# A change to a kernel

A Trainium2 kernel in Tile. Each change is traced through the code before it is run; then its result is given, and at the end why.

## The inputs

From the reference program:

~~~python
D_MODEL = 1024
BATCH = 1
SEQ = 256
DEPTH = 2
CTX_LEN = 256
GRID_W = 64
HEAD_DIM = 64
BRANCH_W = D_MODEL // 2
N_BRANCH = 4
NA_HEADS = BRANCH_W // HEAD_DIM
NA_WIN_H = 8
NA_WIN_W = 16
ROPE_THETA = 10000.0
ROPE_AXIS_DIM = HEAD_DIM // 2
ROPE_FREQS = ROPE_AXIS_DIM // 2
FNET_GROUPS = 4
FNET_GROUP_W = BRANCH_W // FNET_GROUPS
GMLP_CHUNK = 128
GMLP_GROUPS = 8
GMLP_GROUP_W = BRANCH_W // GMLP_GROUPS
HGRN_HEADS = 8
HGRN_DK = BRANCH_W // HGRN_HEADS
HGRN_DV = BRANCH_W // HGRN_HEADS
HGRN_CHUNK = 64
EPS = 1e-6
F_FLOOR = 1e-30
NEG_INF = -1e30
F32 = jnp.float32
IN_NAMES = ('a_q', 'a_k', 'a_v', 'a_g', 'b_x', 'b_g', 'c_u', 'c_v', 'c_g',
            'd_q', 'd_f_fwd', 'd_f_bwd', 'd_i', 'd_g', 'gate_0', 'gate_1', 'gate_2', 'gate_3')
IN_SIZES = (BRANCH_W,) * 14 + (D_MODEL,) * N_BRANCH
IN_W = 14 * BRANCH_W + N_BRANCH * D_MODEL
kernel_name = 'hybrid_gated_branch_flow_block'
_drawn_inputs = setup_inputs
def setup_inputs(seed: int = 0) -> dict:
    key = jax.random.key(seed)
    ks = jax.random.split(key, 18)
    def nrm(k, shape, scale):
        return jax.random.normal(k, shape, F32) * scale
    return {
        'x': nrm(ks[0], (BATCH, SEQ, D_MODEL), 1.0),
        'c': nrm(ks[1], (BATCH, D_MODEL), 1.0),
        'ctx': nrm(ks[2], (BATCH, CTX_LEN, D_MODEL), 1.0),
        'c_ctx': nrm(ks[3], (D_MODEL,), 1.0),
        'w_ada': nrm(ks[4], (DEPTH, D_MODEL, 3 * D_MODEL), D_MODEL ** -0.5),
        'b_ada': nrm(ks[5], (DEPTH, 3 * D_MODEL), 0.02),
        'g_pre': 1.0 + nrm(ks[6], (DEPTH, D_MODEL), 0.02),
        'g_post': 1.0 + nrm(ks[7], (DEPTH, D_MODEL), 0.02),
        'w_in': nrm(ks[8], (DEPTH, D_MODEL, IN_W), D_MODEL ** -0.5),
        'na_rpb': nrm(ks[9], (DEPTH, NA_HEADS, 2 * NA_WIN_H - 1, 2 * NA_WIN_W - 1), 0.5),
        'fnet_w': nrm(ks[10], (DEPTH, FNET_GROUPS, FNET_GROUP_W, FNET_GROUP_W), FNET_GROUP_W ** -0.5),
        'gmlp_norm_g': 1.0 + nrm(ks[11], (DEPTH, BRANCH_W), 0.02),
        'gmlp_ws': nrm(ks[12], (DEPTH, GMLP_GROUPS, GMLP_CHUNK, GMLP_CHUNK), GMLP_CHUNK ** -0.5),
        'gmlp_bs': 1.0 + nrm(ks[13], (DEPTH, GMLP_GROUPS, GMLP_CHUNK), 0.02),
        'hgrn_lb_logits': nrm(ks[14], (DEPTH, 2, BRANCH_W), 0.5),
        'hgrn_norm_g': 1.0 + nrm(ks[15], (DEPTH, BRANCH_W), 0.02),
        'w_branch': nrm(ks[16], (DEPTH, N_BRANCH, BRANCH_W, D_MODEL), BRANCH_W ** -0.5),
        'w_out': nrm(ks[17], (DEPTH, D_MODEL, D_MODEL), D_MODEL ** -0.5),
    }
def setup_inputs(seed=0):
    import zlib
    import numpy as np
    out = dict(_drawn_inputs(seed))
    spreads = {}
    factors = {'g_post': 3.794,
     'gmlp_norm_g': 22.497,
     'gmlp_bs': 22.401,
     'hgrn_norm_g': 29.742,
     'na_rpb': 8.0}
    for name, (base, spread) in spreads.items():
        noise = np.random.default_rng([zlib.crc32(name.encode()), seed]).standard_normal(out[name].shape)
        drawn = base * np.exp(spread * noise) if base else spread * noise
        out[name] = jnp.asarray(drawn.astype(out[name].dtype))
    for name, factor in factors.items():
        out[name] = (out[name] * factor).astype(out[name].dtype)
    return out
~~~

## The kernel

This version passes the check below. Parts that the changes do not touch are left out, as marked.

~~~python
import heapq
from contextlib import ExitStack
import numpy as np
import concourse.bass as bass
import concourse.tile as tile
from concourse import mybir
from concourse._compat import with_exitstack
F32 = mybir.dt.float32
F32R = mybir.dt.float32r
BF16 = mybir.dt.bfloat16
I32 = mybir.dt.int32
U8 = mybir.dt.uint8
AF = mybir.ActivationFunctionType
ALU = mybir.AluOpType
AX = mybir.AxisListType
D = 1024
NK = 8
EPS = 1e-6
NLEV = 6
NSLOT = 18
NAMES = ['a_q', 'a_k', 'a_v', 'a_g', 'b_x', 'b_g', 'c_u', 'c_v', 'c_g', 'd_q', 'd_f_fwd', 'd_f_bwd', 'd_i', 'd_g']
TGROUPS = ['a_v', 'c_v', 'd_i']
MGROUPS = [n for n in NAMES if n not in TGROUPS]
def V(ap, off, dims):
    part = list(ap.ap)[0]
    return bass.AP(tensor=ap.tensor, offset=ap.offset + off, ap=[list(part)] + [list(d) for d in dims])
# ... lines 27 to 33 left out
        self.ready = 0.0
# ... lines 35 to 44 left out
        self.ready = max(self.ready, self.pe)
    def transpose(self, out, in_, identity):
        self.nc.tensor.transpose(out, in_, identity)
        self.pe += 0.11
        self.ready = max(self.ready, self.pe)
# ... lines 50 to 67 left out
            c.ready = t
        return call
class Order:
    LAG = 0.3
    def __init__(self, clock, dma, prepare):
# ... lines 73 to 80 stand in the diff
        self.n += 1
    def step(self):
        t, _, name, gen = heapq.heappop(self.heap)
        c = self.c
        c.pe = max(c.pe, t)
        c.ready = t
        try:
            next(gen)
        except StopIteration:
            self.open.discard(name)
            return
        heapq.heappush(self.heap, (c.ready + self.LAG, self.n, name, gen))
        self.n += 1
# ... lines 94 to 97 left out
    def need(self, *names):
# ... lines 99 to 102 left out
    def load(self):
        moved = True
        while moved:
            moved = False
            while self.units and len(self.raw) < 3:
                u = self.units.pop(0)
                self.raw.append((u, self.dma(u)))
            for i, (u, r) in enumerate(self.raw):
# ... lines 111 to 117 stand in the diff
                    del self.raw[i]
                    moved = True
                    break
    def take(self, key):
        while key not in self.ready:
            before = len(self.raw), len(self.units)
            self.load()
            assert key in self.ready or (len(self.raw), len(self.units)) != before, key
        return self.ready.pop(key)
    def release(self, kind="w"):
        self.flight[kind] -= 1
    def run(self, tasks):
        for t in tasks:
            self.c.ready = self.c.pe
            for what in t:
                if what is not None:
                    self.need(*what)
                self.c.ready = self.c.pe
                self.tick()
@with_exitstack
def block(ctx: ExitStack, tc: tile.TileContext, a: dict, out: bass.AP):
    nc = tc.nc
    pool = lambda name, bufs, **kw: ctx.enter_context(tc.tile_pool(name=name, bufs=bufs, **kw))
    cst = pool("cst", 1)
    res = pool("res", 1)
    wp = pool("wp", 4)
    slot = pool("slot", NSLOT)
    hs = pool("hs", 1)
    t2k = pool("t2k", 3)
    sml = pool("sml", 4)
# ... lines 148 to 151 left out
    ck = Clock(nc)
    mm, transpose = ck.matmul, ck.transpose
    act, dve, gps = Eng(ck, nc.scalar, "act"), Eng(ck, nc.vector, "dve"), Eng(ck, nc.gpsimd, "pool")
    def ps_big(name):
        return pp.tile([128, 512], F32, name=name, tag="pp")
    def ps_sm(name):
        return psm.tile([128, 512], F32, name=name, tag="sm")
    def ps_hg(name):
        return phg.tile([128, 512], F32, name=name, tag="hg")
    def big(shape, name, dt=F32):
        return slot.tile(shape, dt, name=name, tag="slot")
    def bigs(n, width, name, dt=F32):
        per = 1024 // width
        tiles = {}
        def at(i):
            if i // per not in tiles:
                tiles[i // per] = big([128, min(per, n), width], f"{name}_{i // per}", dt)
            return tiles[i // per][:, i % per, :]
        return at
    def const(key, shape, dt=F32):
        t = cst.tile(shape, dt, name="c_" + key)
        nc.sync.dma_start(t, a[key])
        return t
# ... lines 175 to 181 left out
        for _ in range(3):
# ... lines 183 to 188 left out
    def split(hi, lo, x):
        act.activation(hi, x, AF.Copy)
        dve.tensor_tensor(out=lo, in0=x, in1=hi.bitcast(F32), op=ALU.subtract)
# ... lines 192 to 194 left out
        raw = wp.tile([128, n], F32, name=u["key"], tag="raw", bufs=3)
        nc.sync.dma_start(raw, u["src"])
        return raw
    def prepare(u, raw):
        if u["kind"] == "v":
            for s in u["streams"]:
                junk = t2k.tile([128, 1024], BF16, name=u["key"] + "j", tag="t2k")
                dve.scalar_tensor_tensor(out=junk, in0=raw, scalar=1.0, in1=cBox[0](s), op0=ALU.mult, op1=ALU.mult,
# ... lines 203 to 210 stand in the diff
    def unit(key, src, kind="w", **kw):
        od.units.append(dict(key=key, src=src.rearrange("p k c -> p (k c)"), kind=kind, **kw))
        return key
    hhi = res.tile([128, NK, 512], F32R, name="hhi")
    hlo = res.tile([128, NK, 512], F32R, name="hlo")
    def proj(ps, w, cols):
        hi, lo = w
        for k in range(NK):
            s = slice(k * 128, k * 128 + 128)
            mm(ps, lhsT=hi[:, s], rhs=hlo[:, k, cols], start=k == 0, stop=False)
            mm(ps, lhsT=lo[:, s], rhs=hhi[:, k, cols], start=False, stop=False)
            mm(ps, lhsT=hi[:, s], rhs=hhi[:, k, cols], start=False, stop=k == NK - 1)
            if k < NK - 1:
                yield
    def tok_product(ps, ws, hi_of, lo_of):
        for k in range(NK):
            hi, lo = ws[k // 4]
            s = slice(k % 4 * 256, k % 4 * 256 + 256)
            mm(ps, lhsT=lo_of(k), rhs=hi[:, s], start=k == 0, stop=False)
            mm(ps, lhsT=hi_of(k), rhs=lo[:, s], start=False, stop=False)
            mm(ps, lhsT=hi_of(k), rhs=hi[:, s], start=False, stop=k == NK - 1)
            if k % 2 and k < NK - 1:
                yield
    scA = cst.tile([128, 2, 8], F32, name="scA")
    shB = cst.tile([128, 2, 8], F32, name="shB")
    def set_mod(l, sh, sc):
        for s in range(2):
            dve.tensor_tensor(out=shB[:, s, :], in0=sh[:, :, s], in1=bada[:, l, 0:8], op=ALU.add)
            dve.tensor_tensor(out=scA[:, s, :], in0=sc[:, :, s], in1=bada[:, l, 8:16], op=ALU.add)
            dve.scalar_tensor_tensor(out=scA[:, s, :], in0=scA[:, s, :], scalar=1.0, in1=gpre[:, l, :],
                                     op0=ALU.add, op1=ALU.mult)
    def cond_rows():
        cB = bigs(2, D, "cB")
        for s in range(2):
            nc.sync.dma_start(cB(s), a["crow"][:, s, :].to_broadcast([128, D]))
            sg = big([128, D], "cBs")
# ... lines 247 to 347 stand in the diff
    biast = [cst.tile([128, 512], F32, name=f"biast{i}") for i in range(2)]
    for t in biast:
        gps.memset(t[:, 256:512], 0.0)
    lb1 = cst.tile([128, 8], F32, name="lb1")
    om1 = cst.tile([128, 8], F32, name="om1")
    gts = [cst.tile([128, 8, 2], F32, name=f"gt{l}") for l in range(2)]
    mod1 = cst.tile([128, 16, 2], F32, name="mod1")
    swap = [i ^ 16 for i in range(32)]
    def lower_bounds(lbl):
# ... lines 357 to 364 left out
        dve.reciprocal(lbt, lbt)
        for i in range(2):
            dve.tensor_tensor(out=le[:, i, :], in0=le[:, i, :], in1=lbt, op=ALU.mult)
        dve.tensor_tensor(out=lb1, in0=le[:, 0, :], in1=le[:, 1, :], op=ALU.add)
# ... lines 369 to 375 stand in the diff
        ns = nw // 2
        allc = slice(0, nQ)
        tasks = []
        hp = [slice(0, 64), slice(64, 128)]
        def munit(name, m):
            return unit(f"w{l}{name}{m}", a["win"][l, MGROUPS.index(name) * 4 + m])
        def task(f):
            tasks.append(f())
        def sig(ps, name):
            sg = t2k.tile([128, nQ], F32, name=name + "sg", tag="sg", bufs=2)
# ... lines 386 to 391 stand in the diff
                yield from proj(ps, w, cols)
                od.release()
                done(ps)
            task(f)
        hst = [{} for _ in range(4)]
        I = bigs(4, 512, f"I{l}")
        yDf = bigs(4, nQ, f"yD{l}")
        def gate_done(m, d, cols):
            def done(ps):
# ... lines 401 to 428 left out
            def done(ps):
                sg = sig(ps, f"dg{l}{m}")
                if L0:
                    gs, Sd = (t2k.tile([128, nQ], F32, name=f"{x}{l}{m}", tag=x, bufs=1) for x in ("gs", "Sd"))
                else:
                    both = big([128, 2, nQ], f"gs{l}{m}")
                    gs, Sd = both[:, 0, :], both[:, 1, :]
                hst[m]["Sd"] = Sd.rearrange("p (a b) -> p a b", b=64)
                dve.scalar_tensor_tensor(out=gs, in0=ps, scalar=hng[:, l, m:m + 1], in1=sg, op0=ALU.mult, op1=ALU.mult)
                hst[m]["gs"] = gs
                od.spawn(f"D{l}.{m}", hgrn(m, **hst[m]))
            return done
        def hgrn_query(m):
            simple(munit('d_q', m), f"q{l}{m}", query_done(m))
            simple(munit('d_g', m), f"dg{l}{m}", dgate_done(m))
        def hgrn_proj(m):
            for d, name in enumerate(('d_f_fwd', 'd_f_bwd')):
                simple(munit(name, m), f"z{name}{l}{m}", gate_done(m, d, slice(0, 512)), slice(0, 512))
            hgrn_query(m)
# ... lines 448 to 461 left out
        def hgrn(m, F, K, Q, qk, gs, Sd):
# ... lines 463 to 524 left out
            kt = t2k.tile([128, 4, 128], F32, name=n_ + "kt", tag="t2k")
# ... lines 526 to 534 left out
            for i in range(2):
                dve.tensor_copy(V(s0[hp[i]], i * 64, [[128, 2], [1, 64]]), V(sps[hp[i]], i * 64, [[128, 2], [1, 64]]))
            yield
            ops = ps_hg(n_ + "o")[:, 0:nQ]
# ... lines 539 to 546 stand in the diff
            osq = t2k.tile([128, nQ], F32, name=n_ + "osq", tag="t2k")
            act.activation(osq, ops, AF.Square)
            ready = ck.ready
            dve.tensor_tensor(out=gs, in0=ops, in1=gs, op=ALU.mult)
# ... lines 551 to 565 left out
        def new_y(name):
            return bigs(4, nQ, f"yh{name}{l}", F32R), bigs(4, nQ, f"yl{name}{l}", F32R)
        def rope(src, dst, name):
            sh = t2k.tile([128, 256], F32, name=name + "sh", tag="t1k", bufs=3)
            dve.stream_shuffle(sh, src, swap)
            dve.tensor_tensor(out=sh, in0=sh, in1=sinT, op=ALU.mult)
            dve.tensor_tensor(out=dst, in0=src, in1=cosT, op=ALU.mult)
            dve.tensor_tensor(out=dst, in0=dst, in1=sh, op=ALU.add)
        def attention(m, qkt, Vt, ag, y2):
# ... lines 575 to 581 stand in the diff
                Pq = []
                for qt in range(2):
                    c = slice(qt * 128, qt * 128 + 128)
                    bt = biast[qt]
# ... lines 586 to 589 left out
                    P = t2k.tile([128, 512], F32, name=n_ + "P", tag="P", bufs=2)
# ... lines 591 to 597 left out
                for P, nm in Pq:
                    sm = sml.tile([128, 1], F32, name=n_ + "sm", tag="smx")
                    act.activation(P, P, AF.Exp, bias=nm, accum_out=sm)
                    dve.reciprocal(sm, sm)
# ... lines 602 to 607 stand in the diff
                        for qt in range(2):
                            kt = 2 * kp + b
                            transpose(ps[:, b * 256 + qt * 128:b * 256 + qt * 128 + 128],
                                      Pq[qt][0][:, kt * 128:kt * 128 + 128], eye)
                    o = PT[:, 2 * kp:2 * kp + 2, :].rearrange("p a b -> p (a b)")
                    if kp:
                        act.activation(o, ps, AF.Copy)
# ... lines 615 to 626 stand in the diff
                        mm(ps[:, qt * 256:qt * 256 + 256], lhsT=q[hp[i], c], rhs=k[hp[i], 256:512], start=True, stop=True)
                    nm = sml.tile([128, 2], F32, name=n_ + "cnm", tag="cnm")
                    sm = sml.tile([128, 2], F32, name=n_ + "csm", tag="csm")
                    dve.tensor_reduce(out=nm, in_=ps.rearrange("p (a b) -> p a b", a=2), axis=AX.X, op=ALU.max, negate=True)
                    P = t2k.tile([128, 512], F32, name=n_ + "cP", tag="P", bufs=2)
                    for qt in range(2):
                        c = slice(qt * 256, qt * 256 + 256)
                        act.activation(P[:, c], ps[:, c], AF.Exp, bias=nm[:, qt:qt + 1], accum_out=sm[:, qt:qt + 1])
                    dve.reciprocal(sm, sm)
                    for qt in range(2):
# ... lines 637 to 666 stand in the diff
                    yield (f"A{l}.{m - 2}",)
                    QK = big([128, 1024], f"QK{l}{m}")
                    q, k = QK[:, 0:nQ], QK[:, 512:1024]
                    QR = t2k.tile([128, 512], F32, name=f"QR{l}{m}", tag="QR", bufs=2)
# ... lines 671 to 679 left out
                    ps = ps_big(f"ak{l}{m}")
                    yield from proj(ps, w, slice(0, 512))
                    od.release()
                    act.activation(k, ps, AF.Copy)
# ... lines 684 to 690 stand in the diff
            for i in range(2):
                mm(aps[:, i * 128:i * 128 + 128], lhsT=dftc[:, i * 128:i * 128 + 128], rhs=wf[:, g, :], start=True, stop=True)
            ab = t2k.tile([128, 256], F32, name=n_ + "ab", tag="t1k", bufs=3)
            dve.tensor_copy(ab, aps[:, 0:256])
# ... lines 695 to 745 left out
        def gmlp_tasks():
# ... lines 747 to 756 left out
                    sq = t2k.tile([128, 512], F32, name=f"vsq{l}", tag="t2k")
# ... lines 758 to 765 left out
            for m in range(4):
                kg, ku = munit('c_g', m), munit('c_u', m)
                def f(m=m, kg=kg, ku=ku):
# ... lines 769 to 790 left out
                    od.release()
                    dve.tensor_tensor(out=y, in0=ps, in1=y, op=ALU.mult)
                    split(y2[0](m), y2[1](m), y)
                task(f)
# ... lines 795 to 802 stand in the diff
                kg = unit("w" + n_, a["win"][l, 44 + r * 8 + m])
                if m % 2 == 0:
                    kb = unit("b" + n_, a["wbr"][l, r, m // 2])
                for _ in range((len(fill) + 7 - m) // (8 - m)):
                    unit(**fill.pop(0))
                def f(m=m, n_=n_, kg=kg, kb=kb):
# ... lines 809 to 812 left out
                    sg = sig(gp, n_)
# ... lines 814 to 818 left out
                    for k in range(4):
                        s = slice(m % 2 * 512 + k * 128, m % 2 * 512 + k * 128 + 128)
                        mm(bp, lhsT=wb[0][:, s], rhs=y2[1](k), start=k == 0, stop=False)
                        mm(bp, lhsT=wb[1][:, s], rhs=y2[0](k), start=False, stop=False)
                        mm(bp, lhsT=wb[0][:, s], rhs=y2[0](k), start=False, stop=k == 3)
                        if k == 1:
                            yield
# ... lines 826 to 964 stand in the diff
    t = np.arange(256)
    pos = np.stack([t // 64, t % 64], -1).astype(f)
    inv = (f(10000.0) ** (-np.arange(16, dtype=f) * f(2.0) / f(32))).astype(f)
    ang = (pos[:, :, None] * inv).astype(f)
    cos, sin = np.cos(ang), np.sin(ang)
    d = np.arange(128) % 64
    ax, half, fr = d // 32, (d // 16) % 2, d % 16
    cosT = np.ascontiguousarray(cos[:, ax, fr].T).astype(f)
    sinT = np.ascontiguousarray((sin[:, ax, fr] * np.where(half, 1.0, -1.0)).T).astype(f)
    i = np.arange(128)
    ang = 2 * np.pi * ((i[:, None] * i[None]) % 128) / 128
    dftc = (np.concatenate([np.cos(ang), np.sin(ang)], 1) / np.sqrt(128.0)).astype(f)
# ... lines 977 to 979 left out
    dftn = (np.concatenate([np.cos(ang), sn], 1) / 16.0).astype(f)
    masks = np.zeros((128, NLEV, 64), np.int32)
# ... lines 982 to 984 left out
    hsel = (i[:, None] // 64 == np.arange(2)[None]).astype(f)
    return dict(cosT=cosT, sinT=sinT, dftc=dftc, dftn=dftn, masks=masks, hsel=hsel, eye2=(p == q).astype(f),
                eye=np.eye(128, dtype=f))
def _layout(p):
    f = np.float32
# ... lines 990 to 1000 stand in the diff
    o["gpost"] = c(g["g_post"].reshape(2, 8, 128).transpose(2, 0, 1))
    o["gpre"] = c(g["g_pre"].reshape(2, 8, 128).transpose(2, 0, 1))
    win = g["w_in"]
    cols = np.concatenate([np.arange(512) + 512 * NAMES.index(n) for n in MGROUPS] + [np.arange(7168, 11264)])
    o["win"] = c(win[:, :, cols].reshape(2, 8, 128, 76, 128).transpose(0, 3, 2, 1, 4))
# ... lines 1006 to 1012 stand in the diff
    valid = (col[None] >= start[:, None]) & (col[None] < start[:, None] + 16)
    ri = r[None] - r[:, None] + 7
    ci = np.clip(col[None] - col[:, None] + 15, 0, 30)
    bias = np.where(valid, g["na_rpb"][:, :, ri, ci], f(-1e30))
# ... lines 1017 to 1025 left out
def kernel(**inputs):
    import concourse.bacc as bacc
    from concourse.bass_utils import run_bass_kernel_spmd
    nc = bacc.Bacc("TRN2", target_bir_lowering=False, num_devices=1)
    arrays, args = {}, {}
# ... lines 1031 to 1039 stand in the diff
~~~

## The check

Each version is built for the chip and then run in the instruction-level simulator with its race detector on. The run must end, and the outputs must be finite and agree with the reference within bounds. A version can fail by a data race, a semaphore race, a deadlock, NaN or inf, wrong values, a read of memory that it has not written, or a refusal by the build. The simulator fills memory that was never written with NaN and refuses most reads of bytes that still belong to an earlier tile. Tile gives a tile its slot at its first write; tiles of one tag take their slots in the order in which the code first writes them, while other ready work may be reordered; a deadlock over slots is found when the kernel is built.

## Change 1, to the kernel above

~~~diff
--- before.py
+++ after.py
@@ -73,8 +73,8 @@
         self.c, self.dma, self.prepare = clock, dma, prepare
         self.heap, self.n, self.open = [], 0, set()
         self.units, self.raw, self.ready = [], [], {}
-        self.flight = {"w": 0, "v": 0}
-        self.room = {"w": 4, "v": 1 << 30}
+        self.flight = {"w": 0, "v": 0, "s": 0}
+        self.room = {"w": 4, "v": 1, "s": 1}
     def spawn(self, name, gen):
         self.open.add(name)
         heapq.heappush(self.heap, (self.c.ready + self.LAG, self.n, name, gen))
@@ -111,7 +111,7 @@
                 if any(v["kind"] == u["kind"] for v, _ in self.raw[:i]):
                     continue
                 if self.flight[u["kind"]] < self.room[u["kind"]]:
-                    self.flight[u["kind"]] += u["kind"] != "v"
+                    self.flight[u["kind"]] += u["kind"] == "w"
                     keep, self.c.ready = self.c.ready, 0.0
                     self.ready[u["key"]] = self.prepare(u, r)
                     self.c.ready = keep
@@ -203,8 +203,11 @@
                                          accum_out=u["dst"][:, s:s + 1])
             return None
         n = raw.free_size()
-        hi = wp.tile([128, n], F32R, name=u["key"] + "h", tag="whi", bufs=4)
-        lo = wp.tile([128, n], F32R, name=u["key"] + "l", tag="wlo", bufs=4)
+        if u["kind"] == "s":
+            hi, lo = big([128, n], u["key"] + "h", F32R), big([128, n], u["key"] + "l", F32R)
+        else:
+            hi = wp.tile([128, n], F32R, name=u["key"] + "h", tag="whi", bufs=4)
+            lo = wp.tile([128, n], F32R, name=u["key"] + "l", tag="wlo", bufs=4)
         split(hi, lo, raw)
         return hi, lo
     od = Order(ck, dma, prepare)
@@ -247,101 +250,119 @@
             act.activation(sg, cB(s), AF.Sigmoid)
             dve.tensor_tensor(out=cB(s), in0=cB(s), in1=sg, op=ALU.mult)
         return cB
-    def gate_rows(l, gt, G, ns):
-        gg = sml.tile([128, 2, 8], F32, name=f"gg{l}", tag="gg", bufs=1)
-        for s in range(ns):
-            dve.tensor_tensor(out=gg[:, s, :], in0=gt[:, :, s], in1=bada[:, l, 16:24], op=ALU.add)
-            dve.tensor_tensor(out=gg[:, s, :], in0=gg[:, s, :], in1=gpost[:, l, :], op=ALU.mult)
+    def rms_rows(acc, name):
+        nt = acc.free_size() // 128
+        ps = ps_sm(name + "ss")
+        for t in range(nt):
+            mm(ps[:, t:t + 1], lhsT=acc[:, t * 128:t * 128 + 128], rhs=ones, start=True, stop=True)
+        v = sml.tile([128, nt], F32, name=name + "v", tag="ss")
+        dve.tensor_scalar(out=v, in0=ps[:, 0:nt], scalar1=1.0 / D, scalar2=EPS, op0=ALU.mult, op1=ALU.add)
+        r = rsqrt(v, [128, nt], name)
         yield
-        for s in range(ns):
-            for c in range(2):
-                ps = ps_sm(f"G{l}{s}{c}")
-                for j in range(4):
-                    mm(ps[:, j * 128:j * 128 + 128], lhsT=gg[:, s, 4 * c + j:4 * c + j + 1].to_broadcast([128, 128]),
-                       rhs=eye, start=True, stop=True)
-                act.activation(G(s)[:, c * 512:c * 512 + 512], ps, AF.Copy)
-                yield
-    def normed(xt, y, name):
-        ss = sml.tile([128, 2], F32, name=name + "ss", tag="ss")
-        for i in range(2):
-            act.activation(y(i), xt(i), AF.Square, accum_out=ss[:, i:i + 1])
-        v = sml.tile([128, 2], F32, name=name + "v", tag="ss")
-        dve.tensor_scalar(out=v, in0=ss, scalar1=1.0 / D, scalar2=EPS, op0=ALU.mult, op1=ALU.add)
-        r = rsqrt(v, [128, 2], name)
-        for i in range(2):
-            act.activation(y(i), xt(i), AF.Copy, scale=r[:, i:i + 1])
+        R = ps_sm(name + "R")[:, 0:nt * 128]
+        for t in range(nt):
+            mm(R[:, t * 128:t * 128 + 128], lhsT=r[:, t:t + 1].to_broadcast([128, 128]), rhs=eye, start=True, stop=True)
+        return R
+    def residual(s, x, O, acc, name, last):
+        over4 = lambda R: V(R, 0, [[0, 4], [1, 256]])
+        R = yield from rms_rows(acc, name + "o")
+        for q in range(2):
+            dve.tensor_tensor(out=O[q], in0=O[q], in1=over4(R), op=ALU.mult)
+            dve.tensor_tensor(out=x[q], in0=x[q], in1=O[q], op=ALU.add)
+            if last:
+                nc.sync.dma_start(out[:, 4 * q:4 * q + 4, :], x[q])
+            else:
+                act.activation(O[q], x[q], AF.Square)
+        if last:
+            return
+        dve.tensor_tensor(out=O[0], in0=O[0], in1=O[1], op=ALU.add)
+        for n in (2, 1):
+            dve.tensor_tensor(out=O[0][:, 0:n, :], in0=O[0][:, 0:n, :], in1=O[0][:, n:2 * n, :], op=ALU.add)
+        yield
+        R = yield from rms_rows(O[0][:, 0, :], name + "x")
+        for q in range(2):
+            y = big([128, 4, 256], name + f"y{q}")
+            dve.tensor_tensor(out=y, in0=x[q], in1=over4(R), op=ALU.mult)
+            for jj in range(4):
+                scale_shift(4 * q + jj, s, y[:, jj, :])
+    def scale_shift(k, s, y):
+        cols = slice(s * 256, s * 256 + 256)
+        dve.tensor_scalar(out=y, in0=y, scalar1=scA[:, s, k:k + 1], scalar2=shB[:, s, k:k + 1],
+                          op0=ALU.mult, op1=ALU.add)
+        split(hhi[:, k, cols], hlo[:, k, cols], y)
     cT = const("cT", [128, NK, 2])
-    XS = []
-    for s, key in enumerate(("x", "ctx")):
-        xt = bigs(2, D, f"x0{s}")
-        for i in range(2):
-            nc.sync.dma_start(xt(i), a[key][:, i, :])
-        XS.append(xt)
+    xT = [big([128, 2, 512], f"xT{q}") for q in range(4)]
+    for q in range(4):
+        nc.sync.dma_start(xT[q], a["xT"][:, 2 * q:2 * q + 2].rearrange("p k s t -> p k (s t)"))
     eye = const("eye", [128, 128])
-    for c in range(4):
-        for kq in range(4):
-            unit(f"wa{c}{kq}", a["wada0"][c, kq])
-    od.load()
     bada = const("bada", [128, 2, 24])
     gpre = const("gpre", [128, 2, 8])
-    csig = cst.tile([128, NK, 2], F32, name="csig")
-    act.activation(csig, cT, AF.Sigmoid)
-    silc = cst.tile([128, NK, 2], F32, name="silc")
-    dve.tensor_tensor(out=silc, in0=csig, in1=cT, op=ALU.mult)
-    c4 = cst.tile([128, NK, 4], F32R, name="c4")
-    act.activation(c4[:, :, 0:2], silc, AF.Copy)
-    dve.tensor_tensor(out=c4[:, :, 2:4], in0=silc, in1=c4[:, :, 0:2].bitcast(F32), op=ALU.subtract)
-    ys = [bigs(2, D, f"n0y{s}") for s in range(2)]
-    yT = bigs(NK, 512, "yT")
-    def start():
-        for s in range(2):
-            normed(XS[s], ys[s], f"n0{s}")
-        tps = ps_sm("adaT")
-        for c in range(4):
-            ps = ps_big(f"ada{c}")[0:4, :]
-            for kq in range(4):
-                hi, lo = od.take(f"wa{c}{kq}")
-                for k in range(2):
-                    s = slice(k * 512, k * 512 + 512)
-                    mm(ps, lhsT=c4[:, 2 * kq + k, :], rhs=lo[:, s], start=kq + k == 0, stop=False)
-                    mm(ps, lhsT=c4[:, 2 * kq + k, :], rhs=hi[:, s], start=False, stop=2 * kq + k == NK - 1)
+    ones = cst.tile([128, 1], F32, name="ones")
+    gps.memset(ones, 1.0)
+    def start(first, rest):
+        csig = cst.tile([128, NK, 2], F32, name="csig")
+        act.activation(csig, cT, AF.Sigmoid)
+        silc = cst.tile([128, NK, 2], F32, name="silc")
+        dve.tensor_tensor(out=silc, in0=csig, in1=cT, op=ALU.mult)
+        c4 = cst.tile([128, NK, 4], F32R, name="c4")
+        act.activation(c4[:, :, 0:2], silc, AF.Copy)
+        dve.tensor_tensor(out=c4[:, :, 2:4], in0=silc, in1=c4[:, :, 0:2].bitcast(F32), op=ALU.subtract)
+        sq = [big([128, 2, 512], f"xq{q}") for q in range(4)]
+        for q in range(4):
+            act.activation(sq[q], xT[q], AF.Square)
+        od.load()
+        gps.tensor_tensor(out=sq[0], in0=sq[0], in1=sq[1], op=ALU.add)
+        dve.tensor_tensor(out=sq[2], in0=sq[2], in1=sq[3], op=ALU.add)
+        dve.tensor_tensor(out=sq[0], in0=sq[0], in1=sq[2], op=ALU.add)
+        dve.tensor_tensor(out=sq[0][:, 0, :], in0=sq[0][:, 0, :], in1=sq[0][:, 1, :], op=ALU.add)
+        R_ = yield from rms_rows(sq[0][:, 0, :], "x0")
+        R = t2k.tile([128, 512], F32, name="x0Rs", tag="t2k")
+        act.activation(R, R_, AF.Copy)
+        for q in range(4):
+            gps.tensor_tensor(out=xT[q], in0=xT[q], in1=V(R, 0, [[0, 2], [1, 512]]), op=ALU.mult)
+        yield
+        places = [ps_big, ps_big, ps_big, ps_sm, ps_sm, ps_hg]
+        gens = []
+        def more(upto):
+            for g in gens:
+                while g[1] < upto:
+                    next(g[0], None)
+                    g[1] += 1
+        for j in range(NK):
+            ps = ps_sm(f"ada{j}")[0:4, 0:256]
+            for half in range(2):
+                hi, lo = od.take(f"wa{j}{half}")
+                for k in range(4):
+                    s = slice(k * 256, k * 256 + 256)
+                    mm(ps, lhsT=c4[:, 4 * half + k, :], rhs=lo[:, s], start=half + k == 0, stop=False)
+                    mm(ps, lhsT=c4[:, 4 * half + k, :], rhs=hi[:, s], start=False, stop=4 * half + k == NK - 1)
                 od.release()
                 od.load()
-                k = 4 * c + kq - 4
-                if 0 <= k < NK:
-                    tp = ps_sm(f"n0T{k}")
-                    for t in range(4):
-                        transpose(tp[:, t * 128:t * 128 + 128], ys[t // 2](t % 2)[:, k * 128:k * 128 + 128], eye)
-                    dve.tensor_copy(yT(k), tp)
-            rows = t2k.tile([4, 512], F32, name=f"adarows{c}", tag="t2k")
+            rows = t2k.tile([4, 256], F32, name=f"adarows{j}", tag="t1k", bufs=3)
             act.activation(rows, ps, AF.Copy)
-            for j in range(4):
-                m = 4 * c + j
-                transpose(tps[:, 4 * m:4 * m + 4], rows[:, j * 128:j * 128 + 128], eye[0:4, 0:4])
-        hl = sml.tile([128, 16, 4], F32, name="adahl", tag="adahl", bufs=1)
-        dve.tensor_copy(hl, tps[:, 0:64].rearrange("p (a b) -> p a b", b=4))
-        t = sml.tile([128, 16, 2], F32, name="adat", tag="adat", bufs=1)
-        dve.tensor_tensor(out=t, in0=hl[:, :, 0:2], in1=hl[:, :, 2:4], op=ALU.add)
-        set_mod(0, t[:, 0:8, :], t[:, 8:16, :])
-        for k in range(NK):
-            h = yT(k)
+            if j >= 2 and j - 2 < len(first):
+                key, _ = first[j - 2]
+                w = od.take(key)
+                ps = places[j - 2]("first" + key)
+                gens.append([proj(ps, w, slice(0, 512)), 0, ps])
+            more(j)
+            tps = ps_hg(f"adaT{j}")[:, 0:8]
+            for i in range(2):
+                transpose(tps[:, 4 * i:4 * i + 4], rows[:, i * 128:i * 128 + 128], eye[0:4, 0:4])
+            t = sml.tile([128, 2, 4], F32, name=f"adat{j}", tag="adat")
+            dve.tensor_copy(t, tps.rearrange("p (a b) -> p a b", b=4))
+            dve.tensor_tensor(out=t[:, :, 0:2], in0=t[:, :, 0:2], in1=t[:, :, 2:4], op=ALU.add)
+            dve.tensor_scalar(out=shB[:, :, j], in0=t[:, 0, 0:2], scalar1=bada[:, 0, j:j + 1], scalar2=None, op0=ALU.add)
+            dve.tensor_scalar(out=t[:, 1, 2:4], in0=t[:, 1, 0:2], scalar1=bada[:, 0, 8 + j:9 + j], scalar2=1.0,
+                              op0=ALU.add, op1=ALU.add)
+            dve.tensor_scalar(out=scA[:, :, j], in0=t[:, 1, 2:4], scalar1=gpre[:, 0, j:j + 1], scalar2=None, op0=ALU.mult)
             for s in range(2):
-                c = slice(s * 256, s * 256 + 256)
-                dve.tensor_scalar(out=h[:, c], in0=h[:, c], scalar1=scA[:, s, k:k + 1],
-                                  scalar2=shB[:, s, k:k + 1], op0=ALU.mult, op1=ALU.add)
-            split(hhi[:, k, :], hlo[:, k, :], h)
-    def tail(xt, O, s, name):
-        normed(xt, O, name)
-        yield
-        cols = slice(s * 256, s * 256 + 256)
-        for k in range(NK):
-            ps = ps_sm(name + f"T{k}")
-            for i in range(2):
-                transpose(ps[:, i * 128:i * 128 + 128], O(i)[:, k * 128:k * 128 + 128], eye)
-            h = t2k.tile([128, 256], F32, name=name + "h", tag="t1k", bufs=3)
-            dve.tensor_scalar(out=h, in0=ps[:, 0:256], scalar1=scA[:, s, k:k + 1], scalar2=shB[:, s, k:k + 1],
-                              op0=ALU.mult, op1=ALU.add)
-            split(hhi[:, k, cols], hlo[:, k, cols], h)
+                scale_shift(j, s, xT[j // 2][:, j % 2, s * 256:s * 256 + 256])
+        rest()
+        for (gen, _, ps), (_, done) in zip(gens, first):
+            for _ in gen:
+                pass
+            done(ps)
     masks = cst.tile([128, NLEV, 64], U8, name="masks")
     qz = cst.tile([128, 1024], F32, name="qz")
     gps.memset(qz, 0.0)
@@ -369,7 +390,7 @@
         dve.tensor_tensor(out=lb1, in0=lb1, in1=le[:, 0, :], op=ALU.subtract)
         dve.tensor_scalar(out=lb1, in0=lb1, scalar1=0.0, scalar2=None, op0=ALU.max)
         dve.tensor_scalar(out=om1, in0=lb1, scalar1=-1.0, scalar2=1.0, op0=ALU.mult, op1=ALU.add)
-    def layer(l, stream):
+    def layer(l, stream, first):
         L0 = l == 0
         nQ = 512 if L0 else 256
         nw = nQ // 128
@@ -386,6 +407,10 @@
             act.activation(sg, ps, AF.Sigmoid)
             return sg
         def simple(key, name, done, cols=allc):
+            if L0 and len(first) < 6:
+                od.units[-1]["kind"] = "s"
+                first.append((key, done))
+                return
             def f():
                 w = od.take(key)
                 ps = ps_big(name)[:, 0:cols.stop - cols.start]
@@ -539,8 +564,8 @@
             for d in range(2):
                 mm(ops[:, 0:256], lhsT=s0[:, d, :], rhs=Q[:, 1 - d, 0:256], start=d == 0, stop=False, skip_group_check=True)
             for w in range(nw):
-                for i in range(2):
-                    for rel in range(2):
+                for rel in range(2):
+                    for i in range(2):
                         sw = w ^ rel
                         mm(ops[hp[i], w * 128:w * 128 + 128], lhsT=I(sw)[:, m * 128 + i * 64:m * 128 + i * 64 + 64],
                            rhs=S[rel][:, 2 * sw + i, :], start=w >= 2 and rel == 0, stop=rel == 1, skip_group_check=True)
@@ -575,7 +600,7 @@
             while f"A{l}.{m - 1}" in od.open:
                 yield
             q, qr, k, kr = qkt
-            ops = None
+            PTs = []
             for i in range(2):
                 head = 2 * m + i
                 n_ = f"a{l}{head}"
@@ -602,6 +627,7 @@
                     dve.tensor_scalar(out=P, in0=P, scalar1=sm, scalar2=None, op0=ALU.mult)
                 yield
                 PT = big([128, 4, 256], n_ + "PT")
+                PTs.append(PT)
                 for kp in range(2):
                     ps = ps_sm(n_ + f"t{kp}")
                     for b in range(2):
@@ -615,12 +641,16 @@
                     else:
                         dve.tensor_copy(o, ps)
                 yield
-                if ops is None:
-                    ops = ps_sm(f"ao{l}{m}")[:, 0:nQ]
-                vc = slice(head * 64, head * 64 + 64)
-                for kt in range(4):
-                    mm(ops[hp[i], 0:256], lhsT=Vt(kt)[:, vc], rhs=PT[:, kt, :], start=kt == 0, stop=kt == 3)
-                if L0:
+            ops = ps_sm(f"ao{l}{m}")[:, 0:nQ]
+            for kt in range(4):
+                for i in range(2):
+                    head = 2 * m + i
+                    mm(ops[hp[i], 0:256], lhsT=Vt(kt)[:, head * 64:head * 64 + 64], rhs=PTs[i][:, kt, :],
+                       start=kt == 0, stop=kt == 3)
+            if L0:
+                PTc = big([128, 2, 512], f"ac{m}PT")
+                for i in range(2):
+                    n_ = f"a{l}{2 * m + i}"
                     ps = ps_sm(n_ + "cs")
                     for qt in range(2):
                         c = slice(256 + qt * 128, 384 + qt * 128)
@@ -637,30 +667,33 @@
                         c = slice(qt * 256, qt * 256 + 256)
                         dve.tensor_scalar(out=P[:, c], in0=P[:, c], scalar1=sm[:, qt:qt + 1], scalar2=None, op0=ALU.mult)
                     yield
-                    PTc = t2k.tile([128, 512], F32, name=n_ + "cPT", tag="P", bufs=2)
                     ps = ps_sm(n_ + "ct")
                     for b in range(2):
                         for qt in range(2):
                             transpose(ps[:, b * 256 + qt * 128:b * 256 + qt * 128 + 128],
                                       P[:, qt * 256 + b * 128:qt * 256 + b * 128 + 128], eye)
-                    act.activation(PTc, ps, AF.Copy)
+                    act.activation(PTc[:, i, :], ps, AF.Copy)
                     yield
-                    for kt in range(2):
-                        mm(ops[hp[i], 256:512], lhsT=Vt(2 + kt)[:, vc], rhs=PTc[:, kt * 256:kt * 256 + 256],
-                           start=kt == 0, stop=kt == 1)
+                for kt in range(2):
+                    for i in range(2):
+                        head = 2 * m + i
+                        mm(ops[hp[i], 256:512], lhsT=Vt(2 + kt)[:, head * 64:head * 64 + 64],
+                           rhs=PTc[:, i, kt * 256:kt * 256 + 256], start=kt == 0, stop=kt == 1)
             y = t2k.tile([128, nQ], F32, name=f"ya{l}{m}", tag="t2k")
             dve.tensor_tensor(out=y, in0=ops, in1=ag, op=ALU.mult)
             split(y2[0](m), y2[1](m), y)
-        def attention_tasks():
+        def attention_gates():
             sa = bigs(4, nQ, f"sa{l}")
             for m in range(4):
                 def done(ps, m=m):
                     sg = sig(ps, f"ag{l}{m}")
                     dve.tensor_tensor(out=sa(m), in0=ps, in1=sg, op=ALU.mult)
                 simple(munit('a_g', m), f"ag{l}{m}", done)
+            y2 = new_y('A')
+            return y2, lambda: attention_tasks(sa, y2)
+        def attention_tasks(sa, y2):
             Vt = bigs(4, 512, f"V{l}")
             toks('a_v', Vt, range(4))
-            y2 = new_y('A')
             for m in range(4):
                 kq, kk = munit('a_q', m), munit('a_k', m)
                 def f(m=m, kq=kq, kk=kk):
@@ -684,7 +717,6 @@
                     rope(k[:, 0:256], kr, f"rk{l}{m}")
                     od.spawn(f"A{l}.{m}", attention(m, (q, qr, k, kr), Vt, sa(m), y2))
                 task(f)
-            return y2
         def fourier(g, z, sg, y2):
             n_ = f"f{l}{g}"
             aps = ps_sm(n_ + "ab")
@@ -795,8 +827,8 @@
             return y2
         mg2 = bigs(8, nQ, f"mg{l}")
         mh, ml = bigs(8, nQ, f"mh{l}", F32R), bigs(8, nQ, f"ml{l}", F32R)
-        G = bigs(ns, D, f"G{l}")
-        def merge(r, y2, need, fill=()):
+        G = sml.tile([128, 2, 8], F32, name=f"gg{l}", tag="gg", bufs=2)
+        def merge(r, y2, need, fill=(), turn=1):
             fill, pair = list(fill), [None]
             for m in range(8):
                 n_ = f"g{l}{r}{m}"
@@ -826,139 +858,145 @@
                     if m % 2:
                         od.release()
                     mg = mg2(m)
-                    if r == 0:
+                    if turn == 0:
                         dve.tensor_tensor(out=mg, in0=bp, in1=sg, op=ALU.mult)
                     else:
                         dve.tensor_tensor(out=sg, in0=bp, in1=sg, op=ALU.mult)
-                        (dve if r == 3 else gps).tensor_tensor(out=mg, in0=mg, in1=sg, op=ALU.add)
-                    if r == 3:
+                        (dve if turn == 3 else gps).tensor_tensor(out=mg, in0=mg, in1=sg, op=ALU.add)
+                    if turn == 3:
                         split(mh(m), ml(m), mg)
                 task(f)
         def finish(s):
-            keys = [[unit(f"wo{l}{s}{u}{kh}", a["wout"][l, u, kh]) for kh in range(2)] for u in range(4)]
+            keys = [unit(f"wo{l}{s}{j}", a["wout"][l, j]) for j in range(8)]
             def f():
-                yield (f"G{l}",)
-                xt = stream[s]
+                x = stream[s]
                 if L0:
-                    xt = bigs(2, D, f"xr{s}")
-                    for t in range(2):
-                        nc.sync.dma_start(xt(t), a["ctx" if s else "x"][:, t, :])
-                O = bigs(2, D, f"O{l}{s}")
-                ss = sml.tile([128, 2, 4], F32, name=f"oss{l}{s}", tag="oss")
-                for u in range(4):
-                    ws = [od.take(k) for k in keys[u]]
-                    for t in range(2):
-                        ps = ps_big(f"o{l}{s}{u}{t}")[:, 0:256]
-                        c = slice(s * 256 + t * 128, s * 256 + t * 128 + 128)
-                        yield from tok_product(ps, ws, lambda k: mh(k)[:, c], lambda k: ml(k)[:, c])
-                        sq = t2k.tile([128, 256], F32, name=f"osq{l}", tag="t1k", bufs=3)
-                        act.activation(sq, ps, AF.Square, accum_out=ss[:, t, u:u + 1])
-                        o = slice(u * 256, u * 256 + 256)
-                        ck.ready = ck.pe
-                        dve.tensor_tensor(out=O(t)[:, o], in0=ps, in1=G(s)[:, o], op=ALU.mult)
-                        yield
+                    x = [big([128, 4, 256], f"xr{s}{q}") for q in range(2)]
+                    for q in range(2):
+                        nc.sync.dma_start(x[q], a["xT"][:, 4 * q:4 * q + 4, s, :])
+                O = [big([128, 4, 256], f"O{l}{s}{q}") for q in range(2)]
+                acc = t2k.tile([128, 256], F32, name=f"oacc{l}{s}", tag="oacc", bufs=2)
+                c = slice(s * 256, s * 256 + 256)
+                for j in range(8):
+                    hi, lo = od.take(keys[j])
+                    ps = ps_big(f"o{l}{s}{j}")[:, 0:256]
+                    for k in range(NK):
+                        w = slice(k * 128, k * 128 + 128)
+                        mm(ps, lhsT=hi[:, w], rhs=ml(k)[:, c], start=k == 0, stop=False)
+                        mm(ps, lhsT=lo[:, w], rhs=mh(k)[:, c], start=False, stop=False)
+                        mm(ps, lhsT=hi[:, w], rhs=mh(k)[:, c], start=False, stop=k == NK - 1)
+                        if k < NK - 1:
+                            yield
                     od.release()
-                    od.release()
-                for t in range(2):
-                    v = sml.tile([128, 1], F32, name=f"ov{l}{s}{t}", tag="ov")
-                    dve.tensor_reduce(out=v, in_=ss[:, t, :], axis=AX.X, op=ALU.add)
-                    dve.tensor_scalar(out=v, in0=v, scalar1=1.0 / D, scalar2=EPS, op0=ALU.mult, op1=ALU.add)
-                    r = rsqrt(v, [128, 1], f"or{l}{s}{t}")
-                    dve.scalar_tensor_tensor(out=xt(t), in0=O(t), scalar=r, in1=xt(t), op0=ALU.mult, op1=ALU.add)
-                    if not L0:
-                        nc.sync.dma_start(out[t * 128:t * 128 + 128, :], xt(t))
-                stream[s] = xt
-                if L0:
-                    od.spawn(f"h1.{s}", tail(xt, O, s, f"n1{s}"))
+                    sq = acc if j == 0 else t2k.tile([128, 256], F32, name=f"osq{l}", tag="t1k", bufs=3)
+                    act.activation(sq, ps, AF.Square)
+                    if j:
+                        gps.tensor_tensor(out=acc, in0=acc, in1=sq, op=ALU.add)
+                    dve.tensor_scalar(out=O[j // 4][:, j % 4, :], in0=ps, scalar1=G[:, s, j:j + 1], scalar2=None, op0=ALU.mult)
+                    yield
+                stream[s] = x
+                od.spawn(f"h{l + 1}.{s}", residual(s, x, O, acc, f"r{l}{s}", not L0))
             task(f)
         def then(f):
             def g():
                 f()
                 yield
             task(g)
-        if L0:
-            hgrn_proj(0)
-        else:
-            names = [(m, d, name) for m in range(2) for d, name in enumerate(('d_f_fwd', 'd_f_bwd'))]
-            keys = [munit(name, m) for m, d, name in names]
-            def kv():
-                yield ("h1.1",)
-                ws = [od.take(k) for k in keys]
-                for s in (1, 0):
-                    if not s:
-                        yield ("h1.0",)
-                    cols = slice(s * 256, s * 256 + 256)
-                    for (m, d, name), w in zip(names, ws):
-                        ps = ps_big(f"z{l}{m}{d}{s}")[:, 0:256]
-                        yield from proj(ps, w, cols)
-                        if not s:
-                            od.release()
-                        gate_done(m, d, cols)(ps)
-                        yield
-            task(kv)
-            hgrn_query(0)
-        toks('d_i', I, range(4))
-        if not L0:
-            hgrn_query(1)
-        yA = attention_tasks()
         def wait(*names):
             def g():
                 yield names
             task(g)
+        def gates():
+            for s in range(ns):
+                dve.tensor_tensor(out=G[:, s, :], in0=gts[l][:, :, s], in1=bada[:, l, 16:24], op=ALU.add)
+                dve.tensor_tensor(out=G[:, s, :], in0=G[:, s, :], in1=gpost[:, l, :], op=ALU.mult)
+        fill = ()
         if L0:
+            hgrn_proj(0)
+            yA, attend = attention_gates()
+            toks('d_i', I, range(4))
+            attend()
             wait(f"D{l}.0")
             hgrn_proj(1)
-        else:
-            wait(f"D{l}.0")
+            merge(0, yA, (f"A{l}",), turn=0)
+            wait(f"D{l}.1")
             hgrn_proj(2)
-        merge(0, yA, (f"A{l}",))
-        wait(f"D{l}.1")
-        if L0:
-            hgrn_proj(2)
-        else:
-            hgrn_proj(3)
-        if L0:
             then(lambda: cBox.append(cond_rows()))
-        yB = fourier_tasks()
-        if L0:
+            yB = fourier_tasks()
             wait(f"D{l}.2")
             hgrn_proj(3)
-        fill = ()
-        if L0:
             fill = ([dict(key=f"v0{m}", src=a["wadaT"][0, 16 + m], kind="v", dst=gts[0][:, m, :], streams=(0, 1)) for m in range(8)]
                     + [dict(key=f"v1{m}", src=a["wadaT"][1, m], kind="v", dst=mod1[:, m, :], streams=(0, 1)) for m in range(16)]
                     + [dict(key=f"v2{m}", src=a["wadaT"][1, 16 + m], kind="v", dst=gts[1][:, m, :], streams=(0,)) for m in range(8)])
-        merge(1, yB, (f"B{l}",), fill[:16])
-        wait(f"D{l}")
-        yC = gmlp_tasks()
-        merge(2, yC, None, fill[16:])
+            merge(1, yB, (f"B{l}",), fill[:16])
+            wait(f"D{l}")
+            yC = gmlp_tasks()
+            merge(2, yC, None, fill[16:])
+        else:
+            wait("h1.0")
+            yA, attend = attention_gates()
+            yB = fourier_tasks()
+            wait("h1.1")
+            hgrn_proj(0)
+            toks('d_i', I, range(4))
+            hgrn_proj(1)
+            attend()
+            wait(f"D{l}.0")
+            hgrn_proj(2)
+            merge(1, yB, (f"B{l}",), turn=0)
+            wait(f"D{l}.1")
+            hgrn_proj(3)
+            merge(0, yA, (f"A{l}",))
+            yC = gmlp_tasks()
+            merge(2, yC, None)
+            wait(f"D{l}")
         yD = new_y('D')
         then(lambda: [split(yD[0](m), yD[1](m), yDf(m)) for m in range(4)])
         if L0:
             then(lambda: set_mod(1, mod1[:, 0:8, :], mod1[:, 8:16, :]))
-        then(lambda: od.spawn(f"G{l}", gate_rows(l, gts[l], G, ns)))
-        merge(3, yD, None)
+        then(gates)
+        merge(3, yD, None, turn=3)
+        finish(0)
         if L0:
             finish(1)
-        finish(0)
         return tasks
-    T = layer(0, XS) + layer(1, XS)
-    start()
-    m32 = big([128, NLEV, 64], "m32", I32)
-    nc.sync.dma_start(m32, a["masks"])
-    dve.tensor_copy(masks, m32)
-    eye2 = const("eye2", [128, 64])
-    hsel = const("hsel", [128, 2])
-    hng = const("hng", [128, 2, 4])
-    lbl = const("lbl", [128, 2, 8])
-    lower_bounds(lbl)
-    cosT = const("cosT", [128, 256])
-    sinT = const("sinT", [128, 256])
-    gpost = const("gpost", [128, 2, 8])
-    gmg = const("gmg", [128, 2, 4])
-    dftc = const("dftc", [128, 256])
-    dftn = const("dftn", [128, 512])
+    first, stream = [], [None, None]
+    T = layer(0, stream, first)
+    T += layer(1, stream, [])
+    early = [u for u in od.units if u["kind"] == "s"]
+    late = [u for u in od.units if u["kind"] != "s"]
+    od.units = []
+    for j in range(NK):
+        for half in range(2):
+            unit(f"wa{j}{half}", a["wada0"][j, half])
+        if j and early:
+            od.units.append(early.pop(0))
+    od.units += late
+    def rest():
+        m32 = big([128, NLEV, 64], "m32", I32)
+        nc.sync.dma_start(m32, a["masks"])
+        dve.tensor_copy(masks, m32)
+        for t, key in late_consts:
+            nc.sync.dma_start(t, a[key])
+        lower_bounds(lbl)
+    def later(key, shape):
+        t = cst.tile(shape, F32, name="c_" + key)
+        late_consts.append((t, key))
+        return t
+    late_consts = []
+    eye2 = later("eye2", [128, 64])
+    hsel = later("hsel", [128, 2])
+    hng = later("hng", [128, 2, 4])
+    lbl = later("lbl", [128, 2, 8])
+    cosT = later("cosT", [128, 256])
+    sinT = later("sinT", [128, 256])
+    gpost = later("gpost", [128, 2, 8])
+    gmg = later("gmg", [128, 2, 4])
+    dftc = later("dftc", [128, 256])
+    dftn = later("dftn", [128, 512])
     wf = cst.tile([128, 4, 128], F32, name="wf")
+    for _ in start(first, rest):
+        pass
     od.run(T)
 def _consts():
     f = np.float32
@@ -990,11 +1028,10 @@
     o = _consts()
     c = np.ascontiguousarray
     g = {k: np.asarray(v) for k, v in p.items()}
-    o["x"] = c(g["x"][0].reshape(2, 128, D).transpose(1, 0, 2))
-    o["ctx"] = c(g["ctx"][0].reshape(2, 128, D).transpose(1, 0, 2))
+    o["xT"] = c(np.stack([g["x"][0], g["ctx"][0]]).reshape(2, 256, 8, 128).transpose(3, 2, 0, 1))
     o["cT"] = c(np.stack([g["c"][0], g["c_ctx"]]).reshape(2, 8, 128).transpose(2, 1, 0))
     ada = g["w_ada"]
-    o["wada0"] = c(ada[0, :, 0:2048].reshape(4, 2, 128, 4, 512).transpose(3, 0, 2, 1, 4))
+    o["wada0"] = c(ada[0, :, 0:2048].reshape(2, 4, 128, 2, 8, 128).transpose(4, 0, 2, 1, 3, 5).reshape(8, 2, 128, 4, 256))
     o["wadaT"] = c(ada.reshape(2, 1, 1024, 24, 128).transpose(0, 3, 4, 1, 2))
     o["crow"] = c(np.stack([g["c"][0], g["c_ctx"]])[None])
     o["bada"] = c(g["b_ada"].reshape(2, 24, 128).transpose(2, 0, 1))
@@ -1006,7 +1043,7 @@
     cols = np.concatenate([np.arange(512) + 512 * NAMES.index(n) for n in TGROUPS])
     o["wtk"] = c(win[:, :, cols].reshape(2, 2, 4, 128, 3, 2, 256).transpose(0, 4, 5, 1, 3, 2, 6))
     o["wbr"] = c(g["w_branch"].reshape(2, 4, 4, 128, 4, 2, 128).transpose(0, 1, 4, 3, 5, 2, 6).reshape(2, 4, 4, 128, 8, 128))
-    o["wout"] = c(g["w_out"].reshape(2, 2, 4, 128, 4, 256).transpose(0, 4, 1, 3, 2, 5))
+    o["wout"] = c(g["w_out"].reshape(2, 8, 128, 8, 128).transpose(0, 3, 2, 1, 4))
     t = np.arange(256)
     r, col = t // 64, t % 64
     start = np.clip(col - 8, 0, 48)
@@ -1031,9 +1068,8 @@
     for name, v in _layout(inputs).items():
         arrays["in_" + name] = v
         args[name] = nc.dram_tensor("in_" + name, v.shape, mybir.dt.from_np(v.dtype), kind="ExternalInput").ap()
-    out = nc.dram_tensor("out", (256, D), F32, kind="ExternalOutput").ap()
+    out = nc.dram_tensor("out", (128, 8, 256), F32, kind="ExternalOutput").ap()
     with tile.TileContext(nc) as tc:
-        if True:
-            block(tc, args, out)
+        block(tc, args, out)
     r = run_bass_kernel_spmd(nc, [arrays], core_ids=[0])
-    return r.results[0]["out"].reshape(1, 256, D)
+    return np.ascontiguousarray(r.results[0]["out"].transpose(2, 1, 0)).reshape(1, 256, D)
~~~

### Trace

1. The hunks in order.
- `Order`: new kind "s" with room 1; only "w" counts as in flight.
- `prepare`: "s" weights take two "slot" tiles.
- `rms_rows`, `residual`, `scale_shift` replace `gate_rows`, `normed`, `tail`. They use PSUM tag "sm" and tags "ss" and "slot".
- New `xT`, `ones` and `start`: PSUM tags "pp", "sm", "hg"; tags "t1k", "adat".
- `layer` and `simple` divert up to six layer-0 projections into `first`.
- hgrn: the `rel` and `i` loops are swapped.
- attention: the PV matmuls are deferred; `PTs` and `PTc` are slot tiles.
- `G` becomes [128,2,8]; `merge` gains `turn`.
- `finish` is feature-major; new tag "oacc".
- Task order changes; constants load in `rest`.
- Host layouts of `xT`, `wada0`, `wout`, `out` change.

2. Which calls fill `first`? `hgrn_proj(0)` gives d_f_fwd, d_f_bwd, d_q, d_g. `attention_gates` gives a_g 0 and 1. That makes six, matching `places`. `munit` is evaluated before `simple` runs, so `od.units[-1]` is the right unit. These are never counted in flight and never released, which is consistent.

3. Does `proj` read `hhi[:,k]` before `scale_shift` writes it? Each `next` emits one k.
- At j=2, generator 0 is created and `more(2)` emits k=0,1, written in trips 0 and 1.
- At j=5, `more(5)` emits up to k=4.
- At j=7 it emits up to k=6; the drain after `rest()` emits k=7.

No read comes ahead of its write. The `done` callbacks use `hng`, and they run after `rest()`.

4. Can `od.take` always progress? The unit order is wa00, wa01, wa10, wa11, s0, wa20, wa21, s1, and so on up to s5 after wa61.
- The first `load` prepares wa00 to wa11 (flight 4) and s0 at once; raw then holds wa20, wa21, s1.
- s1 is prepared, wa30 enters, and raw is full of "w" units.
- From then on each release prepares one w unit and admits at least one more unit, so s_n arrives well before trip n+2.

The assert is not hit.

5. Are 18 slots enough in `start`? `xT` holds up to 4 until trip 7. `sq` holds 4, which die after `rms_rows`. The s weights hold up to 12 until the drain. That is 4+12=16.
- s2 (slots 13-14 counting `sq`) comes after `sq` has been read, so the `sq` slots are free again.
- `m32` is the 17th, and `xT` is freed by the last `scale_shift`.
- The `done` callbacks allocate in lines 401 to 428, which are left out. They only need slots that `xT` and finished weights return, and those releases depend on matmuls already written.

No cycle shows here.

6. PSUM in `start`. The pool sizes are in lines 148 to 151, which are left out. The chip has 8 banks.
- "pp" holds 3 tiles from j=4 to the drain.
- "sm" holds first3 from j=5 and first4 from j=6, while `ada6` and `ada7` need another, so 3 are needed.
- "hg" holds first5 from j=7 while `adaT7` needs a second. first5's k=7 depends on `adaT7`, so 2 are needed.

The total is 3+3+2=8, which just fits the chip. Whether the pools are split this way is not printed. With fewer "hg" or "sm" buffers the build would find a deadlock.

7. PSUM written-bits in attention. `ops` rows 0:64 and 64:128 are different quadrants, and the Trainium skill (PSUM — Partial Sum Buffer) says groups in different quadrants of one bank are independent. Interleaving i=0,1 with `start=kt == 0` is therefore sound in value. Both use row tile 0 with K=128 and differ only in column tile. The context group `ops[hp[i], 256:512]` clears bits after columns 0:256 are complete, and the data stays. This loop carries no `skip_group_check`. The two open groups sit on disjoint partitions.

8. The swapped hgrn loop. For w=2 the order is rel0/i0 start, rel0/i1 start, rel1/i0, rel1/i1. Each quadrant pair sees start then accumulate. For w=0,1 there is no start, and the matmuls add onto the `s0` product on all 128 partitions. Per quadrant the sequence is unchanged.

9. Is "sm" pressure in attention worse? `ops` was already held across `cs` and `ct`, and it is now taken later. Slot use rises: two `PT` tiles are live at once, and `PTc` [128,2,512] fp32 is 4 KiB. `PTs` die at the PV matmuls before `PTc` is written. The net growth is about one slot, while `G` returns 2 slots and `XS` returns 4.

10. `rms_rows` operands. `acc[:, t*128:...]` as lhsT with `ones` [128,1] gives per-token sums on partitions. The second matmul, `r[:,t]` broadcast against `eye`, gives out[m,n]=r[n,t], which is the token scale in every partition.
- Column-wise `start=True` groups are single matmuls, so nothing accumulates.
- All operands are plain fp32, and N=1 is within limits.
- In `start`, nt=4 and R is copied to SBUF before GpSimd reads it, so GpSimd never touches PSUM.
- In `residual`, VectorE reads `over4(R)` as its only PSUM input.
- `yield from` returns R before the first VectorE read with no yield between.

11. `residual` values. `acc` sums `Square(ps)` over j and the ones-matmul sums over partitions, which covers 1024 features. `O` is `ps*G`, then times R, then added to x. The second norm computes O[0]+O[1], folds 0:2 += 2:4, then 0 += 1, covering all 8 chunks. `scale_shift` writes `hhi` columns s*256. For s=0, all layer-0 readers of `hhi` (through `merge(3)`) were written earlier. `set_mod(1)` also precedes it.

12. Layouts.
- `wada0`: the reshape gives (half,k,p,which,j,c), transposed to (j,half,p,k,which,c). Columns 0:128 are shift and 128:256 are scale.
- `t[:,i,0:2]+t[:,i,2:4]` sums hi and lo per stream. `bada` j and 8+j match, and `shB[:, :, j]` has shape [128,2].
- `xT` is (p,k,s,t), which matches both DMA views.
- `wout` is (l,j,p,k,c), a valid lhsT, and `mh(k)` is feature-major.
- `out` (p,j,t) transposes to (t,j,p).

These all agree.

13. Layer-1 ordering. The attention gates and Fourier use `allc` 0:256 after "h1.0". `hgrn_proj` uses 0:512 after "h1.1". `turn=0` goes to r=1, which is emitted first, and `turn=3` is last. `G` for layer 1 has its own buffer and reads `gts[1]` stream 0 only. During `finish(1)` of layer 0, the h1.0 generator interleaves and writes only stream-0 columns.
- Live slots at that point: mh/ml 8, x 4, O 4, y 2, so 18 at worst. `mg` is freed after the splits. y0 is released after its own `scale_shift`, and O[1] of stream 0 dies earlier.
- In layer 1, `sa` and `yB` live longer. The Fourier and gMLP allocations, `need`/`tick` and the final drain of "h2.0" are in left-out lines. If `od.run` did not drain open generators, `out` would stay unwritten.

14. Weighing. No printed line gives a certain fault. The possible faults:
- a slot or PSUM deadlock at build (steps 6, 13);
- a refusal of the interleaved groups or of space for "oacc", about 2 KiB (step 7);
- an undrained final `residual`.

The riskiest new access is `proj` reading `hhi[:,k]` inside `start`. It is closed by `more(j)` standing before trip j's `scale_shift` with bound j. A pass is forecast, with deadlock as the next most likely result.

Verdict before the run: it passes the check (chance of passing: 57 in 100).

### Result

The version produced NaN or inf.

~~~text
output 0 (1, 256, 1024): relative error nan (under 2e-2 is asked for); farthest at (0, 0, 0): nan for 6.81854248046875; 262144 of 262144 elements are not finite
~~~

## Trying a fix

Step 13, in its last sentence, found this fault. All 262144 elements are non-finite because the printed `run` ends without stepping its heap, after layer 1's `finish(0)` spawned "h2.0", the only writer of `out`. A closing `wait("h2.0")` supplies the missing drain through the existing `need`.

~~~diff
--- before.py
+++ after.py
@@ -960,4 +960,6 @@
         if L0:
             finish(1)
+        else:
+            wait("h2.0")
         return tasks
     first, stream = [], [None, None]
~~~

The last task now yields the name "h2.0", so `run` calls `need` on it and `residual` emits both of its output DMAs before the block closes. No "slot" tile is added. The unwritten output may have hidden another fault, such as wrong values in the new layouts. A pass is the likelier result. Chance of passing: 80 in 100.

The patched version deadlocked.

~~~text
DeadlockException: Deadlock detected!
Tile h13s0_11646 (needed by I-11647, InstMemset from kernel.py::56) is waiting for a slot of tag 's0' of pool 'hs' (bufs=1); all of that tag's slots are held by h12s0_10622.
Tile a17PT_9736 (needed by I-9748, InstActivation from kernel.py::56) is waiting for a slot of tag 'slot' of pool 'slot' (bufs=18); all of that tag's slots are held by F12_9285, I1_0_7775, I1_1_7842, K12_9286, Q12_9411, V1_0_8252, V1_1_8347, a16PT_9461, gs12_9449, mg1_0_9523, sa1_0_7038, xr00_6348, xr01_6349, yD1_0_8482, yhA1_0_8948, yhB1_0_7293, ylA1_0_8949, ylB1_0_7294.
Tile g116b_9906 (needed by I-9907, InstMatmult from kernel.py::36) is waiting for a slot of tag 'pp' of pool 'pp' (bufs=3); all of that tag's slots are held by g114b_9778, g115b_9840, g116_9854.
[cut]
~~~

### A second try, on top of the first

The run no longer shows NaN; the build now stops earlier, so the first cause stays untested, and a fault over slots shows. The message, cut at its end, has `a17PT_9736` waiting for one of 18 "slot" slots. Change 1 collects both heads in `PTs`, so `a16PT_9461` waits for head 7; its new task order puts `merge(1, yB, ..., turn=0)` beside attention and `hgrn(2)`, so `mg1_0` and both `yB` halves are live too. `gs12_9449` takes a whole slot for [128, 2, 256], half of one. A repair can supply one slot without new memory. Layer 1 can use tags "gs" and "Sd", 2 KiB each from layer 0: pairs m and m + 2 share a tag, and `wait(f"D{l}.0")` and `wait(f"D{l}.1")` already separate them. This keeps the deferred products and the task order.

~~~diff
--- before.py
+++ after.py
@@ -457,5 +457,5 @@
                     gs, Sd = (t2k.tile([128, nQ], F32, name=f"{x}{l}{m}", tag=x, bufs=1) for x in ("gs", "Sd"))
                 else:
-                    both = big([128, 2, nQ], f"gs{l}{m}")
+                    both = t2k.tile([128, 2, nQ], F32, name=f"gs{l}{m}", tag=("gs", "Sd")[m % 2], bufs=1)
                     gs, Sd = both[:, 0, :], both[:, 1, :]
                 hst[m]["Sd"] = Sd.rearrange("p (a b) -> p a b", b=64)
~~~

With `gs12` out of the pool, 17 slots are held and `a17PT` takes the 18th. The two heads' products then free both `PT` tiles, and the end of attention frees `sa` and `V`, ahead of what the other half of `mg` needs. Tile sizes per tag stay at 2 KiB. The count is tight, later peaks with the gated-MLP tasks rest on left-out lines, and a wrong value may still be hidden. Chance of passing: 62 in 100.

The patched version passed the check.

The run confirms that the two patches together close both faults. The patched version was not run on a chip, the first patch alone deadlocked, and the second alone was not run. It cures them and keeps the order of tasks. Layer 1 gives up slot buffers for `gs` and `Sd` and shares two. That `need` steps "h2.0" rested on left-out lines. A drain at the end of `run` would mend the first fault generally.

## Why change 1 failed

A spawned generator emits instructions only when `step` calls `next(gen)`. This comes from the code. Here `od.spawn` follows the last `yield` of the last task, and so comes after every `tick` and `need` in `run`. In the passing kernel the store stood inside the task under `if not L0`, and `finish` spawned only `tail`, under `if L0`, with later tasks yielding "h1.1" and "h1.0". A chip would be harmed too, since the program never writes the output.

The second fault follows another rule: a tile keeps its slot until its last use, and tiles of one tag are first written in code order. In layer 1 only the last `residual` reads the two tiles of `stream[0]`. While it was never stepped, nothing held them through that layer. Stepping it keeps both live to the end, and the pool then runs out. So the first fault hid the second.

The trace in hindsight. Step 13 reached the spot and set it aside: "`need`/`tick` and the final drain of "h2.0" are in left-out lines." That is false for the drain. `run` is printed whole, and the diff shows `def _consts()` directly after `od.run(T)`. An unseen drain was assumed, so "No printed line gives a certain fault" in step 14 is false, and that step listed a certain fault among the "possible" ones.

Step 9 is also off in "`XS` returns 4": `xT` takes four slots in its place, and `XS` was last read in `start`, so it held no slot during attention. "`G` returns 2 slots" is off in the same way: the old `G` was first written by `gate_rows`, after the layer's attention, and last read in `finish`. Step 9 thus set slots that were not returned during attention against the growth that a second live `PT` brings.

Step 14 named a deadlock as the next most likely result after a pass. The failing version built and ran without one, but it appeared once the last `residual` was stepped. The refusal of the interleaved groups did not occur: the patched version keeps them and passed.

To carry over. When a change moves an output store into a spawned generator, find the printed line that steps it after the spawn. If the spawn follows the last `yield` of the last task and the run loop has no final drain, the store is never emitted. Then recount the slots with the generator's reads included, because they keep tiles live that the missing code had let go.
